# A change to a kernel

A Trainium2 kernel in raw Bass. Each change is traced through the code before it is run; then its result is given, and at the end why.

## The inputs

From the reference program:

~~~python
D_MODEL = 2048
BATCH = 1
SEQ = 256
DEPTH = 1
N_HEADS_MLA = 8
Q_LORA = 512
KV_LORA = 256
MLA_NOPE = 128
MLA_ROPE = 64
MLA_V = 128
MLA_QK = MLA_NOPE + MLA_ROPE
DIL_GROUPS = ((128, 1), (512, 4), (2048, 16))
N_DIL_GROUPS = len(DIL_GROUPS)
N_HEADS_DIL = 8
DIL_HEAD = 128
DIL_ROT = DIL_HEAD // 4
ROPE_THETA = 500000.0
D_FF = 5632
PLE_DIM = 256
EPS = 1e-6
Q_BLOCK = 128
NEG = -1e30
OFF_CQ = 0
OFF_CKV = OFF_CQ + Q_LORA
OFF_KR = OFF_CKV + KV_LORA
OFF_DIL = OFF_KR + MLA_ROPE
DIL_QKV = N_DIL_GROUPS * 3 * N_HEADS_DIL * DIL_HEAD
OFF_GATE = OFF_DIL + DIL_QKV
N_BRANCH = 2
D_IN = OFF_GATE + N_BRANCH * D_MODEL
kernel_name = "hybrid_mla_dilated_gated_macaron"
_drawn_inputs = setup_inputs
def setup_inputs(seed: int = 0) -> dict:
    key = jax.random.key(seed)
    ks = jax.random.split(key, 32)
    f32 = jnp.float32
    def nrm(k, shape, fan):
        return jax.random.normal(k, shape, f32) * fan ** -0.5
    def gain(k, shape):
        return 1.0 + 0.1 * jax.random.normal(k, shape, f32)
    Dp = DEPTH
    return {
        "x": jax.random.normal(ks[0], (BATCH, SEQ, D_MODEL), f32),
        "p": jax.random.normal(ks[1], (DEPTH, BATCH, SEQ, PLE_DIM), f32),
        "positions": jnp.arange(SEQ, dtype=jnp.int32)[None, :]
        + jax.random.randint(ks[2], (BATCH, 1), 0, 4096, dtype=jnp.int32),
        "g_ffn1": gain(ks[3], (Dp, D_MODEL)),
        "w1_gate": nrm(ks[4], (Dp, D_MODEL, D_FF), D_MODEL),
        "w1_up": nrm(ks[5], (Dp, D_MODEL, D_FF), D_MODEL),
        "w1_down": nrm(ks[6], (Dp, D_FF, D_MODEL), D_FF),
        "g_mix": gain(ks[7], (Dp, D_MODEL)),
        "w_in": nrm(ks[8], (Dp, D_MODEL, D_IN), D_MODEL),
        "g_cq": gain(ks[9], (Dp, Q_LORA)),
        "w_uq": nrm(ks[10], (Dp, Q_LORA, N_HEADS_MLA * MLA_QK), Q_LORA),
        "g_ckv": gain(ks[11], (Dp, KV_LORA)),
        "w_ukv": nrm(ks[12], (Dp, KV_LORA, N_HEADS_MLA * (MLA_NOPE + MLA_V)), KV_LORA),
        "g_q_mla": gain(ks[13], (Dp, MLA_QK)),
        "g_k_mla": gain(ks[14], (Dp, MLA_QK)),
        "g_q_dil": gain(ks[15], (Dp, N_DIL_GROUPS, DIL_HEAD)),
        "g_k_dil": gain(ks[16], (Dp, N_DIL_GROUPS, DIL_HEAD)),
        "w_br_mla": nrm(ks[17], (Dp, N_HEADS_MLA * MLA_V, D_MODEL), N_HEADS_MLA * MLA_V),
        "w_br_dil": nrm(ks[18], (Dp, N_HEADS_DIL * DIL_HEAD, D_MODEL), N_HEADS_DIL * DIL_HEAD),
        "w_o": nrm(ks[19], (Dp, D_MODEL, D_MODEL), D_MODEL),
        "g_ffn2": gain(ks[20], (Dp, D_MODEL)),
        "w2_gate": nrm(ks[21], (Dp, D_MODEL, D_FF), D_MODEL),
        "w2_up": nrm(ks[22], (Dp, D_MODEL, D_FF), D_MODEL),
        "w2_down": nrm(ks[23], (Dp, D_FF, D_MODEL), D_FF),
        "g_ple": gain(ks[24], (Dp, D_MODEL)),
        "w_ple_gate": nrm(ks[25], (Dp, D_MODEL, D_MODEL), D_MODEL),
        "w_ple_proj": nrm(ks[26], (Dp, PLE_DIM, D_MODEL), PLE_DIM),
    }
def setup_inputs(seed=0):
    import zlib
    import numpy as np
    out = dict(_drawn_inputs(seed))
    spreads = {}
    factors = {'g_cq': 6.361,
     'g_ckv': 4.235,
     'g_q_mla': 6.081,
     'g_k_mla': 6.695,
     'g_q_dil': 6.84,
     'g_k_dil': 7.211,
     'g_ple': 37.093,
     'g_ffn2': 3.411}
    for name, (base, spread) in spreads.items():
        noise = np.random.default_rng([zlib.crc32(name.encode()), seed]).standard_normal(out[name].shape)
        drawn = base * np.exp(spread * noise) if base else spread * noise
        out[name] = __import__('jax').numpy.asarray(drawn.astype(out[name].dtype))
    for name, factor in factors.items():
        out[name] = (out[name] * factor).astype(out[name].dtype)
    return out
~~~

## The kernel

This version passes the check below. Parts that the changes do not touch are left out, as marked.

~~~python
from contextlib import ExitStack
import concourse.bass as bass
from concourse import mybir
ALU = mybir.AluOpType
ACT = mybir.ActivationFunctionType
AX_X = mybir.AxisListType.X
F32 = mybir.dt.float32
F32R = mybir.dt.float32r
BF16 = mybir.dt.bfloat16
I32 = mybir.dt.int32
ds = bass.ds
P = 128
BANK = 512
SLOTS = 4
UNIT = 1024
EPS = 1e-6
PRIMED = 1
# ... lines 18 to 24 left out
        self.eng, self.sem, self.n, self.past = eng, sem, 0, 0
# ... lines 26 to 34 left out
def hybrid_layer(nc, out, x, p, positions, g_ffn1, w1_gate, w1_up, w1_down, g_mix, w_in, g_cq, w_uq,
# ... lines 36 to 38 left out
    _, S, D = x.shape
    FF = w1_gate.shape[2]
    PLE = p.shape[3]
    LQ, LKV = g_cq.shape[1], g_ckv.shape[1]
    QK = g_q_mla.shape[1]
    GROUPS, HD = g_q_dil.shape[1:]
    NOPE = HD
    ROPE = QK - NOPE
    H = w_br_dil.shape[1] // HD
# ... lines 48 to 51 left out
    T, KD, KF = S // P, D // P, FF // P
# ... lines 53 to 55 left out
    NG = LQ // P + LKV // P
    FFN_TURNS, FFN_BODY = FF // BANK, 2 * KD // 2
    MERGE_TURNS, MERGE_BODY = D // BANK, 2 * (KD // 2 + H // 2)
# ... lines 59 to 62 left out
    (U_GU1, U_DOWN1, U_LAT, U_V0, U_UQ, U_UKV, U_V1, U_QK, U_V2, U_MERGE, U_WO, U_GU2, U_DOWN2, U_PLE) = starts
    UNITS = sum(counts)
    assert all(n % SLOTS == 0 for n in counts)
    with ExitStack() as ctx:
        def sem(name):
            return ctx.enter_context(nc.semaphore(name))
        def sb(name, shape, dt=F32):
            return ctx.enter_context(nc.sbuf_tensor(name, shape, dt))
        ps = ctx.enter_context(nc.psum_tensor("ps", [P, 8, BANK], F32))
        flat = ps[:, :, :].rearrange("p b c -> p (b c)")
        def banks(b, width):
            return flat[:, b * BANK:b * BANK + width]
# ... lines 75 to 82 stand in the diff
        ident = sb("ident", [P, P])
        ones, early = sb("ones", [P, P]), sb("early", [P, 1])
        inv_row = sb("inv_row", [P, S])
        gcol = sb("gcol", [P, 4 * KD + NG + 2])
        gq_mla, gk_mla = sb("gq_mla", [P, QK]), sb("gk_mla", [P, QK])
        gq_dil, gk_dil = sb("gq_dil", [P, GROUPS, HD]), sb("gk_dil", [P, GROUPS, HD])
        m_mla = sb("m_mla", [P, 2 * P], BF16)
        m_dil = sb("m_dil", [P, GROUPS, 2 * P], BF16)
        sin, cos = sb("sin", [P, T, NF]), sb("cos", [P, T, NF])
# ... lines 92 to 94 left out
        def at(name, where, shape, dt=F32):
            size = 4
            for n in shape[1:]:
                size *= n
            assert where + size <= room, (name, where, size, room)
            return nc.alloc_sbuf_tensor_at(name, shape, dt, offset=base + where)
        KB = 1024
        aTh, aTl = at("aTh", 0, [P, KF, S], F32R), at("aTl", 44 * KB, [P, KF, S], F32R)
        sg, gs = at("sg", 88 * KB, [P, 4, S]), at("gs", 92 * KB, [P, 4, S])
        junk = at("junk", 88 * KB, [P, UNIT])
        diag = at("diag", 98 * KB, [P, T, P])
        grow_1, grow_rest = at("grow_1", 16 * KB, [KD, P]), at("grow_rest", 17 * KB, [3 * KD + NG + 2, P])
        angle, turns, freq = (at(n, 96 * KB + 256 * j, [P, NF]) for j, n in enumerate(("angle", "turns", "freq")))
        pos_i, pos_f = at("pos_i", 96 * KB + 768, [P, T], I32), at("pos_f", 96 * KB + 800, [P, T])
        q_tok, kv_tok = at("q_tok", 0, [P, T, H * QK]), at("kv_tok", 16 * KB, [P, T, H * (NOPE + HD)])
        cTh, cTl = at("cTh", 32 * KB, [P, NG, S], F32R), at("cTl", 38 * KB, [P, NG, S], F32R)
        nT = at("nT", 32 * KB, [P, H, 2, S])
        rh = at("rh", 48 * KB, [P, T, 2, H, ROPE])
        rT = at("rT", 56 * KB, [P, 2, H // 2, S])
        sq = at("sq", 56 * KB, [P, H * QK])
        tmpA, tmpB = at("tmpA", 62 * KB, [P, H, ROPE // 2]), at("tmpB", 63 * KB, [P, H, ROPE // 2])
# ... lines 116 to 129 stand in the diff
        p_tok = at("p_tok", 16 * KB, [P, T, PLE])
        pTh, pTl = at("pTh", 18 * KB, [P, PLE // P, S], F32R), at("pTl", 20 * KB, [P, PLE // P, S], F32R)
        raw_in = [sem(f"raw_in{j}") for j in range(SLOTS)]
        hi_ready, lo_ready = sem("hi_ready"), sem("lo_ready")
        unit_done = sem("unit_done")
        x_in = [sem(f"x_in{j}") for j in range(4)]
        ident_in, row1_in, rows_in, consts_in, gains_in, p_in = (
            sem(n) for n in ("ident_in", "row1_in", "rows_in", "consts_in", "gains_in", "p_in"))
        ones_ready, gains_turned, gcol_ready, angles_ready, tables_ready = (
            sem(n) for n in ("ones_ready", "gains_turned", "gcol_ready", "angles_ready", "tables_ready"))
# ... lines 140 to 147 stand in the diff
        uq_tok, ukv_tok, uq_tok_1, ukv_tok_1 = (sem(n) for n in ("uq_tok", "ukv_tok", "uq_tok_1", "ukv_tok_1"))
        mla_sq, mla_var, mla_dev, mla_inv, mla_scaled, q_rotated, mla_ready, mla_turned, rT_q, rT_k, nT_even, nT_odd = (
            sem(n) for n in ("mla_sq", "mla_var", "mla_dev", "mla_inv", "mla_scaled", "q_rotated", "mla_ready",
                             "mla_turned", "rT_q", "rT_k", "nT_even", "nT_odd"))
        dil_tok, dil_sq, dil_ss, dil_var, dil_dev, dil_ready, dil_turned, dil_T, dil_v = (
            sem(n) for n in ("dil_tok", "dil_sq", "dil_ss", "dil_var", "dil_dev", "dil_ready", "dil_turned",
                             "dil_T", "dil_v"))
# ... lines 155 to 162 stand in the diff
        dve_step = sem("dve_step")
        ssq = small[:, 0:4]
        var, dev, inv, nwt = (small[:, 4 + 2 * j:6 + 2 * j] for j in range(4))
        css, cvar, cdev, cinv, cnwt = (small[:, 12 + 4 * j:16 + 4 * j] for j in range(5))
        mss, mvar, mdev, minv, mnwt = (small[:, 32 + 32 * j:64 + 32 * j] for j in range(5))
        dss, dvar, ddev, dinv, dnwt = (small[:, 32 + 32 * j:48 + 32 * j] for j in range(5))
# ... lines 169 to 171 left out
        PAIRS = [r * KD // 2 + (NG // 2 if r >= 2 else 0) for r in range(4)]
# ... lines 173 to 175 left out
        def _(sp):
            def wide(n, j, w, k, c0, width=UNIT):
                sp.wait_ge(lo_ready, n - (SLOTS - 1))
                sp.dma_start(raw[:, j % SLOTS, 0:width], w[0, k * P:(k + 1) * P, ds(c0, width)])\
                  .then_inc(raw_in[j % SLOTS], 16)
            def square(n, j, w, k, c0, waits=1):
                if waits and not (isinstance(n, int) and n < SLOTS):
                    sp.wait_ge(lo_ready, n + waits - SLOTS)
                sp.dma_start(raw[:, j % SLOTS, :].rearrange("p (k c) -> p k c", k=2),
                             w[0, k * P:(k + 2) * P, ds(c0, BANK)].rearrange("(k p) c -> p k c", p=P))\
                  .then_inc(raw_in[j % SLOTS], 16)
# ... lines 187 to 190 left out
            def load_gains():
                r0 = 0
                for g in (g_mix, g_ffn2, g_ple, g_cq, g_ckv, g_q_mla[:, 0:NOPE], g_k_mla[:, 0:NOPE]):
                    n = g.shape[1] // P
                    sp.dma_start(grow_rest[r0:r0 + n, :], g[0].rearrange("(k p) -> k p", p=P)).then_inc(rows_in, 16)
# ... lines 196 to 277 left out
            for n in range(T * UNIT // BANK):
                t, c0 = n // (UNIT // BANK), UNIT + n % (UNIT // BANK) * BANK
                sp.wait_ge(out_ready, n + 1)
                sp.dma_start(out[0, t * P:(t + 1) * P, c0:c0 + BANK], res[:, t, c0:c0 + BANK]).then_inc(out_done, 16)
            sp.wait_ge(out_done, 6 * 16)
        @block.gpsimd
        def _(pool):
            for s in (gs_ready, am_ready, a_ready, res_ready, dil_turned, dil_T, dil_ready, gi_ready):
                pool.sem_inc(s, PRIMED)
            pool.memset(ones[:, :], 1.0).then_inc(ones_ready, 1)
        @block.tensor
        def _(pe):
            def wide_tile(j, t, k, hi, lo, b0, width, K):
# ... lines 291 to 293 left out
                for a, w, first, last in ((xh, wh, k == 0, False), (xh, wl, False, False), (xl, wh, False, k == K - 1)):
                    for m, (c, e) in enumerate(cols):
                        mm = pe.matmul(ps[:, b0 + 2 * t + m, 0:e - c], a, w[:, s, c:e], start=first, stop=last)
                return mm
            def wide_unit(n, j, k, hi, lo, b0, width, K):
                pe.wait_ge(lo_ready, n + 1)
                for t in range(T):
                    mm = wide_tile(j, t, k, hi, lo, b0, width, K)
                mm.then_inc(unit_done, 1)
            def square_unit(n, j, k, hi, lo, b0, K):
                pe.wait_ge(lo_ready, n + 1)
                s = j % SLOTS
                for kk in range(2):
                    for c in range(4):
                        w0 = kk * BANK + c * P
                        o, end = ps[:, b0 + c // 2, (c % 2) * S:(c % 2 + 1) * S], k + kk == K - 1
                        pe.matmul(o, wh[:, s, w0:w0 + P], hi[:, k + kk, :], start=(k + kk == 0 and c % 2 == 0),
                                  stop=False, skip_group_check=True)
                        pe.matmul(o, wh[:, s, w0:w0 + P], lo[:, k + kk, :], start=False, stop=False,
                                  skip_group_check=True)
# ... lines 314 to 319 stand in the diff
                        for t in range(T):
                            mm = pe.transpose(ps[:, b0 + n, s * S + t * P:s * S + (t + 1) * P],
                                              src[:, t, (2 * p + s) * P:(2 * p + s + 1) * P], ident[:, :])
                    mm.then_inc(turned, 1)
            LEFT, RIGHT = range(KD // 4), range(KD // 4, KD // 2)
            def entry(r, j):
                if j == 0 and r:
                    pe.wait_ge(tr_lo, 2 * PAIRS[r] + KD // 2)
                if j == 2:
                    if r == 0:
                        pe.wait_ge(x_in[2], 16)
                        pe.wait_ge(x_in[3], 16)
                        pe.wait_ge(tr_lo, KD // 2)
                    else:
                        pe.wait_ge(res_ready, PRIMED + 4 * r)
                    turn(res, RIGHT, 4)
                if j == 6:
                    pe.wait_ge(diag_ready, r + 1)
                    pe.wait_ge(tr_lo, 2 * PAIRS[r] + KD // 2 + 2)
                    pe.wait_ge(ones_ready, 1)
                    pe.matmul(ps[:, 4, 0:S], ones[:, :], diag[:, :, :].rearrange("p t c -> p (t c)"),
                              start=True, stop=True).then_inc(row_turned, 1)
            def gate_up(u0, f):
# ... lines 343 to 364 stand in the diff
                    for k in range(K):
                        if half == 0 and k == K - 4:
                            pe.wait_ge(ready, PRIMED + after)
                        if half == 1 and k == 6:
                            pe.wait_ge(res_ready, PRIMED + 4 * (r - 1) + 2)
                            turn(res, LEFT, 0)
                        wide_unit(u0 + half * K + k, k, k, hi, lo, 4 * half, UNIT, K)
            def score(first, u, scores, bank):
# ... lines 373 to 375 left out
                for c, keys, parts in scores(h, t):
                    for m, (q, k) in enumerate(parts):
                        mm = pe.matmul(flat[:, bank * BANK + c:bank * BANK + c + keys], q, k,
                                       start=(m == 0), stop=(m == len(parts) - 1))
                mm.then_inc(score_done, 1)
            def attention(first, scores, values, n_keys, prob, pT, score_bank, turned_bank, out_bank, between):
                def output(u):
# ... lines 383 to 387 left out
                    for m in range(n):
                        mm = pe.matmul(ps[:, out_bank + u % 2, 0:P], values(h, t, m), pT[:, m * P:(m + 1) * P],
                                       start=(m == 0), stop=(m == n - 1))
                    mm.then_inc(pv_done, 1)
                for u, (h, t) in enumerate(items):
# ... lines 393 to 397 left out
                    for m in range(n_keys * (t + 1)):
                        mm = pe.transpose(flat[:, turned_bank * BANK + m * P:turned_bank * BANK + (m + 1) * P],
# ... lines 400 to 439 left out
            def turn_heads(heads):
                for h in heads:
# ... lines 442 to 444 left out
                    for t in range(T):
                        mm = pe.transpose(ps[:, b, S + t * P:S + (t + 1) * P], kv_tok[:, t, c0:c0 + NOPE], ident[:, :])
                    mm.then_inc(mla_turned, 1)
            def mla_scores(h, t):
                q0, r0 = t * P, (h % 2) * ROPE
                keys = (t + 1) * P
# ... lines 451 to 454 left out
            for k in range(KD):
                if k == 10:
# ... lines 457 to 459 left out
                    for a in range(2):
                        for h2 in range(H // 2):
                            for t in range(T):
                                c0 = (h2 % 2) * S + t * P
                                mm = pe.transpose(ps[:, 4 + 2 * a + h2 // 2, c0:c0 + P],
# ... lines 465 to 490 left out
            def qk_pass(s, a, u0, at_last=None):
                for k in range(KD):
                    if k == KD - 1 and at_last:
                        at_last()
                    if k == 11:
                        pe.wait_ge(dil_ready, PRIMED + 2 * s)
                        for h in range(H):
                            for t in range(T):
                                c0 = (4 - 4 * a) * BANK + h * S + t * P
                                mm = pe.transpose(flat[:, c0:c0 + P], tok[:, t, h * HD:(h + 1) * HD], ident[:, :])
                        mm.then_inc(dil_turned, 1)
                    wide_unit(u0 + k, k, k, hTh, hTl, 4 * a, UNIT, KD)
            pe.wait_ge(o_lo, len(items))
            with pe.Fori(0, GROUPS - 1) as g:
                pe.wait_ge(dil_T, PRIMED + 4 * g)
                qk_pass(2 * g + 1, 1, U_QK + KD + g * (2 * KD))
                pe.wait_ge(dil_T, PRIMED + 4 * g + 2)
                qk_pass(2 * g + 2, 0, U_QK + 2 * KD + g * (2 * KD))
            last = 2 * GROUPS - 1
            pe.wait_ge(dil_T, PRIMED + 2 * last - 2)
            qk_pass(last, 1, U_QK + last * KD)
# ... lines 512 to 519 stand in the diff
            def first_scores():
                pe.wait_ge(dil_T, PRIMED + 4 * GROUPS)
                score(len(items), 0, dil_scores, 4)
            pe.wait_ge(dil_T, PRIMED + 2 * last)
            qk_pass(last + 1, 0, U_V2, first_scores)
            def first_gates(u):
                if u == 0:
                    pe.wait_ge(dil_v, 6)
                if u == KD // 2:
                    pe.wait_ge(gate_out, 1)
                square_unit(U_MERGE + u, u, 2 * (u % (KD // 2)), hTh, hTl, 2, KD)
            attention(len(items), dil_scores, dil_values, GROUPS, prob_d, pT_d, 4, 6, 0, first_gates)
            j = KD
            pe.wait_ge(masked, 2 * len(items))
            pe.wait_ge(pT_ready, 2 * len(items))
            for part, (hi, lo) in enumerate(((omh, oml), (odh, odl))):
                if part:
                    pe.wait_ge(o_lo, 2 * len(items))
                for k in range(0, H, 2):
                    square_unit(U_MERGE + j, j, k, hi, lo, 4 + 2 * part, H)
# ... lines 540 to 555 stand in the diff
            gate_up(U_GU2, 1)
            down(U_DOWN2, aTh, aTl, KF, 3, a_ready, 2 * FFN_TURNS - 1, 2 * FFN_TURNS)
            j = 0
            for h in range(2):
                if h:
                    pe.wait_ge(psig_ready, 2)
                for k in range(KD):
                    if h == 0:
                        entry(3, k)
                        if k % 2 == 0:
                            pe.wait_ge(tr_lo, 2 * PAIRS[3] + k + 2)
                        if k == 10:
                            pe.wait_ge(p_in, 16)
                            pe.wait_ge(tr_lo, 2 * PAIRS[3] + KD)
                            for t in range(T):
                                for c in range(PLE // P):
                                    mm = pe.transpose(ps[:, 5, c * S + t * P:c * S + (t + 1) * P],
                                                      p_tok[:, t, c * P:(c + 1) * P], ident[:, :])
                            mm.then_inc(p_turned, 1)
# ... lines 575 to 585 left out
            pe.wait_ge(lo_ready, UNITS)
            for t in range(T):
                for k in range(PLE // P):
                    mm = wide_tile(j + k, t, k, pTh, pTl, 4, UNIT, PLE // P)
                mm.then_inc(last_done, 1)
        @block.scalar
        def _(act):
# ... lines 593 to 596 left out
            def split(n, j):
# ... lines 598 to 600 left out
                if not first:
                    act.wait_ge(unit_done, n - (SLOTS - 1))
                act.activation(wh[:, j % SLOTS, :], raw[:, j % SLOTS, :], ACT.Copy).then_inc(hi_ready, 1)
            def ahead(n, j):
                split(n + SLOTS, j)
            def root(src, dst, ready, count, done):
                act.wait_ge(ready, count)
                act.activation(dst, src, ACT.Sqrt).then_inc(done, 1)
            def high(dst, g0, before, pairs, b0):
                for n, p in enumerate(pairs):
                    act.wait_ge(turned, before + p + 1)
                    for s in range(2):
                        k = 2 * p + s
                        act.activation(dst[:, k, :], ps[:, b0 + n, s * S:(s + 1) * S], ACT.Copy,
                                       scale=gcol[:, g0 + k:g0 + k + 1]).then_inc(tr_hi, 1)
            LEFT, RIGHT = range(KD // 4), range(KD // 4, KD // 2)
            def squares(r, half):
                for t in range(T):
# ... lines 619 to 621 left out
                    else:
                        act.wait_ge(res_ready, PRIMED + 4 * (r - 1) + 2 * half + t + 1)
# ... lines 624 to 627 left out
                                   accum_out=ssq[:, c:c + 1]).then_inc(ss_ready, 1)
            def entry(r, j):
                if j == 0:
                    squares(r, 1)
                if j == 1:
                    high(hTh, r * KD, PAIRS[r], RIGHT, 4)
# ... lines 634 to 657 stand in the diff
                        ahead(u0 + half * K + k, k)
                        if half == 0 and meanwhile:
                            meanwhile(k)
                        if half == 1 and k == 5:
                            squares(r, 0)
                        if half == 1 and k in (6, 8, 10, 12):
                            high(hTh, r * KD, PAIRS[r], LEFT[k // 2 - 3:k // 2 - 2], k // 2 - 3)
            def v_tile(g, b0):
                act.wait_ge(unit_done, (U_V0, U_V1, U_V2)[g] + KD)
                act.activation(vd[:, g, 0:UNIT], banks(b0, UNIT), ACT.Copy, scale=inv[:, 0:1]).then_inc(dil_v, 1)
# ... lines 668 to 727 left out
            for t in range(T):
                for a, (c0, c1) in enumerate(((0, LQ), (LQ, LQ + LKV), (LQ + LKV, LAT))):
                    total = css[:, 2 * t + a:2 * t + a + 1] if a < 2 else kss_m[:, t:t + 1]
                    src = flat[:, 2 * t * BANK + c0:2 * t * BANK + c1]
# ... lines 732 to 750 left out
            for k in range(KD):
# ... lines 752 to 761 left out
                if k in (3, 4, 5, 6):
# ... lines 763 to 765 left out
                    for h in range(H):
                        c = (a * T + t) * H + h
                        src, step = ((q_tok, QK), (kv_tok, NOPE + HD))[a]
# ... lines 769 to 785 left out
            def evict(s, a):
                act.wait_ge(dil_turned, PRIMED + s)
                for t in range(T):
                    act.activation(tok[:, t, :], banks(4 * a + 2 * t, UNIT), ACT.Copy, scale=inv[:, t:t + 1])\
                       .then_inc(dil_tok, 1)
                act.wait_ge(dil_tok, 2 * s + 2)
                for t in range(T):
                    act.activation(banks(4 * a + 2 * t, UNIT), tok[:, t, :], ACT.Square).then_inc(dil_sq, 1)
            def follow(s, a, g, k):
                if k == 2:
                    root(dvar, ddev, dil_var, s + 1, dil_dev)
# ... lines 797 to 804 stand in the diff
                    ahead(U_QK + KD + g * (2 * KD) + k, k)
                    follow(2 * g, 0, g, k)
                evict(2 * g + 1, 1)
                for k in range(KD):
                    ahead(U_QK + 2 * KD + g * (2 * KD) + k, k)
                    follow(2 * g + 1, 1, g, k)
                evict(2 * g + 2, 0)
            last = 2 * GROUPS - 1
# ... lines 813 to 824 left out
            def first_gates(u):
                ahead(U_MERGE + u, u)
                if u == KD // 2 - 1:
                    act.wait_ge(unit_done, U_MERGE + KD // 2)
                    act.activation(sg_first[:, :, :], quad(2), ACT.Copy).then_inc(gate_out, 1)
            attention(len(items), prob_d, pT_d, odh, GROUPS, SCALE_DIL, 6, 0, first_gates)
            def gate(n, dst):
                act.wait_ge(mgi_ready, n)
                act.activation(dst[:, :, :], dst[:, :, :], ACT.Sigmoid).then_inc(msig_ready, 1)
# ... lines 834 to 839 stand in the diff
                if j == KD:
                    gate(2, sg)
            merged(0)
            with act.Fori(1, MERGE_TURNS) as i:
                for j in range(MERGE_BODY):
# ... lines 845 to 851 stand in the diff
            gate_up(U_GU2, 1)
            down(U_DOWN2, KF, 3)
            act.wait_ge(unit_done, U_PLE)
            act.dma_start(p_tok[:, :, :], p[0, 0].rearrange("(t p) c -> p t c", p=P)).then_inc(p_in, 16)
            j = 0
            for h in range(2):
                for k in range(KD + PLE // P):
                    if U_PLE + j + SLOTS < UNITS:
# ... lines 860 to 862 left out
                    if h == 0 and k == 10:
                        act.wait_ge(p_turned, 1)
                        act.activation(pTh[:, :, :], ps[:, 5, :].rearrange("p (k s) -> p k s", s=S), ACT.Copy).then_inc(p_hi, 1)
                    if k == KD - 1:
                        act.wait_ge(unit_done, U_PLE + j + 1)
                        if h == 0:
                            act.wait_ge(inv_ready, 4)
                        for t in range(T):
                            if h:
                                act.wait_ge(res_ready, PRIMED + 12 + t + 1)
# ... lines 873 to 876 left out
        def _(dve):
            chain = Chain(dve, dve_step)
            def split(n, j):
                dve.wait_ge(hi_ready, n + 1)
                dve.tensor_tensor(wl[:, j % SLOTS, :], raw[:, j % SLOTS, :], wh[:, j % SLOTS, :].bitcast(F32),
                                  ALU.subtract).then_inc(lo_ready, 1)
# ... lines 883 to 890 left out
            def rest(dst, hi, g0, before, pairs, b0):
                for n, p in enumerate(pairs):
                    dve.wait_ge(tr_hi, 2 * (before + p) + 2)
                    for s in range(2):
                        k = 2 * p + s
                        dve.scalar_tensor_tensor(out=dst[:, k, :], in0=ps[:, b0 + n, s * S:(s + 1) * S],
                                                 scalar=gcol[:, g0 + k:g0 + k + 1], in1=hi[:, k, :].bitcast(F32),
                                                 op0=ALU.mult, op1=ALU.subtract).then_inc(tr_lo, 1)
            LEFT, RIGHT = range(KD // 4), range(KD // 4, KD // 2)
            def entry(r, j):
                if j == 1:
                    rest(hTl, hTh, r * KD, PAIRS[r], RIGHT, 4)
                if j == 2:
                    dve.wait_ge(ss_ready, 4 * r + 4)
                    chain(dve.tensor_tensor(var, ssq[:, 0:2], ssq[:, 2:4], ALU.add))
                    dve.tensor_scalar(var, var, 1.0 / D, EPS, ALU.mult, ALU.add).then_inc(var_ready, 1)
                    rsqrt(var, dev, inv, nwt, dev_ready, r + 1).then_inc(inv_ready, 1)
                    dve.wait_ge(inv_ready, r + 1)
                    for t in range(T):
                        ins = dve.tensor_scalar(diag[:, t, :], ident[:, :], inv[:, t:t + 1], None, ALU.mult)
                    ins.then_inc(diag_ready, 1)
                if j == 6:
                    dve.wait_ge(row_turned, r + 1)
                    dve.tensor_copy(inv_row[:, :], ps[:, 4, 0:S]).then_inc(row_ready, 1)
                    dve.wait_ge(row_ready, r + 1)
            rms4 = inv_row[:, :].unsqueeze(1).to_broadcast([P, 4, S])
            def gate_up(u0, f):
                def turn(i, j, n):
# ... lines 919 to 925 stand in the diff
                        dve.tensor_tensor(gs[:, :, :], gs[:, :, :], rms4, ALU.mult).then_inc(gs_ready, 1)
# ... lines 927 to 933 stand in the diff
                for j in range(FFN_BODY):
                    ahead(u0 + j, j)
                    entry(2 * f, j)
                    turn(0, j, u0 + j)
                with dve.Fori(1, FFN_TURNS) as i:
                    chain.enter(i - 1, 1)
                    for j in range(FFN_BODY):
                        ahead(u0 + i * FFN_BODY + j, j)
                        turn(i, j, u0 + i * FFN_BODY + j)
                    chain.leave(FFN_TURNS - 1)
            def down(u0, K, r, factor, meanwhile=None):
                for half in range(2):
                    for k in range(K):
                        if k == K - 1:
                            dve.wait_ge(unit_done, u0 + half * K + K)
                            for t in range(T):
                                part = res[:, t, half * UNIT:(half + 1) * UNIT]
                                dve.scalar_tensor_tensor(out=part, in0=banks(4 * half + 2 * t, UNIT), scalar=factor,
                                                         in1=part, op0=ALU.mult, op1=ALU.add).then_inc(res_ready, 1)
# ... lines 953 to 1169 left out
            def gate(n, b0, dst, units):
                dve.wait_ge(unit_done, units)
                dve.tensor_tensor(dst[:, :, :], quad(b0), rms4, ALU.mult).then_inc(mgi_ready, 1)
            attention(len(items), prob_d, dil_mask, odl, odh, GROUPS, SCALE_DIL, 4, 0,
                      lambda u: ahead(U_MERGE + u, u))
            dve.wait_ge(gate_out, 1)
            dve.tensor_tensor(sg_first[:, :, :], sg_first[:, :, :], rms4, ALU.mult).then_inc(mgi_ready, 1)
# ... lines 1177 to 1179 left out
            def product(n, b0, src, dst, units):
                dve.wait_ge(msig_ready, n)
                dve.wait_ge(unit_done, units)
                dve.tensor_tensor(dst[:, :, :], quad(b0), src[:, :, :], ALU.mult).then_inc(mprod_ready, 1)
            def merged(i):
                dve.wait_ge(mprod_ready, 2 * i + 2)
                dve.tensor_tensor(gs[:, :, :], gs[:, :, :], am[:, :, :], ALU.add).then_inc(m_sum, 1)
                dve.wait_ge(mh_ready, i + 1)
                dve.tensor_tensor(mTl[:, ds(i * 4, 4), :], gs[:, :, :],
                                  mTh[:, ds(i * 4, 4), :].bitcast(F32), ALU.subtract).then_inc(m_ready, 1)
            for j in range(KD, MERGE_BODY):
                ahead(U_MERGE + j, j)
                if j == KD + H // 2 - 1:
                    dve.wait_ge(pv_done, 2 * len(items))
                    product(1, 4, sg_first, gs, U_MERGE + j + 1)
                if j == MERGE_BODY - 1:
                    product(2, 6, sg, am, U_MERGE + j + 1)
            merged(0)
            with dve.Fori(1, MERGE_TURNS) as i:
# ... lines 1199 to 1211 stand in the diff
            down(U_DOWN2, KF, 3, 0.5)
            j = 0
            for h in range(2):
                for k in range(KD + PLE // P):
                    if U_PLE + j + SLOTS < UNITS:
                        ahead(U_PLE + j, j)
# ... lines 1218 to 1224 left out
                if h == 0:
                    dve.wait_ge(unit_done, U_PLE + j)
                    for t in range(T):
                        dve.wait_ge(psig_ready, t + 1)
                        part, dst = sgp[:, t, :], res[:, t, 0:UNIT]
                        dve.tensor_tensor(part, part, banks(4 + 2 * t, UNIT), ALU.mult).then_inc(psig_used, 1)
                        dve.wait_ge(psig_used, t + 1)
                        dve.tensor_tensor(dst, dst, part, ALU.add).then_inc(res_ready, 1)
            for t in range(T):
                dve.wait_ge(last_done, t + 1)
                dve.wait_ge(psig_ready, T + t + 1)
                for m in range(UNIT // BANK):
                    part = sgp[:, t, m * BANK:(m + 1) * BANK]
                    dst = res[:, t, UNIT + m * BANK:UNIT + (m + 1) * BANK]
                    dve.tensor_tensor(part, part, ps[:, 4 + 2 * t + m, :], ALU.mult).then_inc(last_used, 1)
                    dve.wait_ge(last_used, t * (UNIT // BANK) + m + 1)
                    dve.tensor_tensor(dst, dst, part, ALU.add).then_inc(out_ready, 1)
# ... lines 1242 to 1245 left out
    P, NEG, THETA = 128, -1e30, 500000.0
# ... lines 1247 to 1275 left out
~~~

## The check

Each version is built for the chip and then run in the instruction-level simulator with its race detector on. The run must end, and the outputs must be finite and agree with the reference within bounds. A version can fail by a data race, a semaphore race, a deadlock, NaN or inf, wrong values, a read of memory that it has not written, or a refusal by the build. The simulator fills memory that was never written with NaN and refuses most reads of bytes that still belong to an earlier tile.

## Change 1, to the kernel above

~~~diff
--- before.py
+++ after.py
@@ -75,8 +75,8 @@
         def quad(b):
             return banks(b, 4 * S).rearrange("p (c s) -> p c s", s=S)
         res = sb("res", [P, T, D])
-        hTh = sb("hTh", [P, KD, S], F32R)
-        hTl = sb("hTl", [P, KD, S], F32R)
+        hT = sb("hT", [P, KD, 2, S], F32R)
+        hTh, hTl = hT[:, :, 0, :], hT[:, :, 1, :]
         raw = sb("raw", [P, SLOTS, UNIT])
         wh = sb("wh", [P, SLOTS, UNIT], F32R)
         wl = sb("wl", [P, SLOTS, UNIT], F32R)
@@ -116,14 +116,17 @@
         k_rot = at("k_rot", 96 * KB, [P, T, ROPE])
         c_tok = at("c_tok", 88 * KB, [P, T, LAT])
         prob_m, pT_m = at("prob_m", 88 * KB, [P, 2, 2 * P]), at("pT_m", 90 * KB, [P, 2 * P])
-        omh, oml = at("omh", 0, [P, H, S], F32R), at("oml", 8 * KB, [P, H, S], F32R)
-        qT, kT = at("qT", 16 * KB, [P, GROUPS, H * S]), at("kT", 40 * KB, [P, GROUPS, H * S])
+        om = at("om", 0, [P, H, 2, S], F32R)
+        omh, oml = om[:, :, 0, :], om[:, :, 1, :]
+        qT, kT = at("qT", 16 * KB, [P, H, GROUPS, S]), at("kT", 40 * KB, [P, H, GROUPS, S])
         vd = at("vd", 64 * KB, [P, GROUPS, T * UNIT])
         tok = at("tok", 88 * KB, [P, T, UNIT])
         ropeA, ropeB = (at(n, 96 * KB + 512 * j, [P, H, ROT // 2]) for j, n in enumerate(("ropeA", "ropeB")))
         prob_d, pT_d = at("prob_d", 88 * KB, [P, 2, 6 * P]), at("pT_d", 94 * KB, [P, 6 * P])
+        apart = at("apart", 97 * KB, [P, 4, S])
         sg_first = at("sg_first", 97 * KB, [P, 4, S])
-        odh, odl = at("odh", 16 * KB, [P, H, S], F32R), at("odl", 40 * KB, [P, H, S], F32R)
+        od = at("od", 16 * KB, [P, H, 2, S], F32R)
+        odh, odl = od[:, :, 0, :], od[:, :, 1, :]
         mTh, mTl = at("mTh", 48 * KB, [P, KD, S], F32R), at("mTl", 64 * KB, [P, KD, S], F32R)
         am = at("am", 80 * KB, [P, 4, S])
         sgp = at("sgp", 0, [P, T, UNIT])
@@ -140,8 +143,8 @@
         ss_ready, var_ready, dev_ready, inv_ready = (sem(n) for n in ("ss_ready", "var_ready", "dev_ready", "inv_ready"))
         diag_ready, row_turned, row_ready = (sem(n) for n in ("diag_ready", "row_turned", "row_ready"))
         turned, tr_hi, tr_lo = sem("turned"), sem("tr_hi"), sem("tr_lo")
-        gi_ready, sig_ready, gs_ready, am_ready, ah_ready, a_ready = (
-            sem(n) for n in ("gi_ready", "sig_ready", "gs_ready", "am_ready", "ah_ready", "a_ready"))
+        third_out, third_in, gi_ready, sig_ready, gs_ready, am_ready, ah_ready, a_ready = (
+            sem(n) for n in ("third_out", "third_in", "gi_ready", "sig_ready", "gs_ready", "am_ready", "ah_ready", "a_ready"))
         res_ready = sem("res_ready")
         lat_tok, lat_ss, lat_var, lat_dev, lat_ready = (
             sem(n) for n in ("lat_tok", "lat_ss", "lat_var", "lat_dev", "lat_ready"))
@@ -155,8 +158,8 @@
         score_done, masked, exp_done, prob_ready, prob_turned, pT_ready, pv_done, o_hi, o_lo = (
             sem(n) for n in ("score_done", "masked", "exp_done", "prob_ready", "prob_turned", "pT_ready",
                              "pv_done", "o_hi", "o_lo"))
-        gate_out, mgi_ready, msig_ready, mprod_ready, m_sum, mh_ready, m_ready = (
-            sem(n) for n in ("gate_out", "mgi_ready", "msig_ready", "mprod_ready", "m_sum", "mh_ready", "m_ready"))
+        gate_out, m_third_out, m_third_in, mgi_ready, msig_ready, mprod_ready, m_sum, mh_ready, m_ready = (
+            sem(n) for n in ("gate_out", "m_third_out", "m_third_in", "mgi_ready", "msig_ready", "mprod_ready", "m_sum", "mh_ready", "m_ready"))
         p_turned, p_hi, p_lo, psig_ready, psig_used, last_done, last_used, out_ready, out_done = (
             sem(n) for n in ("p_turned", "p_hi", "p_lo", "psig_ready", "psig_used", "last_done", "last_used",
                              "out_ready", "out_done"))
@@ -314,6 +317,18 @@
                         mm = pe.matmul(o, wl[:, s, w0:w0 + P], hi[:, k + kk, :], start=False, stop=end,
                                        skip_group_check=True)
                 mm.then_inc(unit_done, 1)
+            def paired_unit(n, j, k, parts, b0, K):
+                pe.wait_ge(lo_ready, n + 1)
+                s = j % SLOTS
+                for kk in range(2):
+                    both = parts[:, k + kk, :, :].rearrange("p a s -> p (a s)")
+                    for c in range(4):
+                        w0, end = kk * BANK + c * P, k + kk == K - 1
+                        pe.matmul(ps[:, b0 + c, :], wh[:, s, w0:w0 + P], both, start=(k + kk == 0), stop=end,
+                                  skip_group_check=True)
+                        mm = pe.matmul(ps[:, b0 + c, 0:S], wl[:, s, w0:w0 + P], both[:, 0:S], start=False, stop=end,
+                                       skip_group_check=True)
+                mm.then_inc(unit_done, 1)
             def turn(src, pairs, b0):
                 for n, p in enumerate(pairs):
                     for s in range(2):
@@ -343,22 +358,23 @@
                 r = 2 * f
                 for j in range(KD // 2):
                     entry(r, j)
-                    if f == 0 and j == 4:
+                    pe.wait_ge(tr_lo, 2 * PAIRS[r] + 2 * j + 2)
+                    if f == 0 and j == KD // 2 - 1:
                         pe.wait_ge(rows_in, 16 * 7)
                         n = 3 * KD + NG + 2
-                        pe.transpose(ps[:, 3, 0:n], grow_rest[:, :], ident[0:n, 0:n]).then_inc(gains_turned, 1)
-                    pe.wait_ge(tr_lo, 2 * PAIRS[r] + 2 * j + 2)
-                    square_unit(u0 + j, j, 2 * j, hTh, hTl, 0, KD)
+                        pe.transpose(ps[:, 7, 0:n], grow_rest[:, :], ident[0:n, 0:n]).then_inc(gains_turned, 1)
+                    paired_unit(u0 + j, j, 2 * j, hT, 0, KD)
                 pe.wait_ge(row_ready, r + 1)
+                pe.wait_ge(gcol_ready, 2)
                 for j in range(KD // 2):
-                    square_unit(u0 + KD // 2 + j, j, 2 * j, hTh, hTl, 4, KD)
+                    paired_unit(u0 + KD // 2 + j, j, 2 * j, hT, 4, KD)
                 with pe.Fori(1, FFN_TURNS) as i:
                     pe.wait_ge(gi_ready, PRIMED + f * FFN_TURNS + i)
                     for j in range(KD // 2):
-                        square_unit(u0 + i * FFN_BODY + j, j, 2 * j, hTh, hTl, 0, KD)
+                        paired_unit(u0 + i * FFN_BODY + j, j, 2 * j, hT, 0, KD)
                     pe.wait_ge(am_ready, PRIMED + f * FFN_TURNS + i)
                     for j in range(KD // 2):
-                        square_unit(u0 + i * FFN_BODY + KD // 2 + j, j, 2 * j, hTh, hTl, 4, KD)
+                        paired_unit(u0 + i * FFN_BODY + KD // 2 + j, j, 2 * j, hT, 4, KD)
             def down(u0, hi, lo, K, r, ready, before, after):
                 pe.wait_ge(ready, PRIMED + before)
                 for half in range(2):
@@ -512,8 +528,7 @@
             def dil_scores(h, t):
                 keys = (t + 1) * P
                 for g in range(GROUPS):
-                    q0, k0 = h * S + t * P, h * S
-                    yield g * keys, keys, [(qT[:, g, q0:q0 + P], kT[:, g, k0:k0 + keys])]
+                    yield g * keys, keys, [(qT[:, h, g, t * P:(t + 1) * P], kT[:, h, g, 0:keys])]
             def dil_values(h, t, m):
                 g, tk = m // (t + 1), m % (t + 1)
                 return vd[:, g, tk * UNIT + h * HD:tk * UNIT + (h + 1) * HD]
@@ -540,16 +555,13 @@
                     j += 1
             with pe.Fori(1, MERGE_TURNS) as i:
                 j = 0
-                for part, (hi, lo, K, b0) in enumerate(((hTh, hTl, KD, 2), (omh, oml, H, 4),
-                                                        (hTh, hTl, KD, 0), (odh, odl, H, 6))):
-                    if part == 0:
-                        pe.wait_ge(mgi_ready, 2 * i)
-                    if part == 1:
-                        pe.wait_ge(mprod_ready, 2 * i - 1)
-                    if part == 3:
-                        pe.wait_ge(mprod_ready, 2 * i)
+                for part, (src, K) in enumerate(((hT, KD), (om, H), (hT, KD), (od, H))):
+                    if part % 2 == 0:
+                        pe.wait_ge(mgi_ready, 2 * i + part // 2)
+                    else:
+                        pe.wait_ge(mprod_ready, 2 * i + part // 2)
                     for k in range(0, K, 2):
-                        square_unit(U_MERGE + i * MERGE_BODY + j, j, k, hi, lo, b0, K)
+                        paired_unit(U_MERGE + i * MERGE_BODY + j, j, k, src, 4 * (part % 2), K)
                         j += 1
             pe.wait_ge(mgi_ready, 2 * MERGE_TURNS)
             down(U_WO, mTh, mTl, KD, 2, m_ready, MERGE_TURNS - 1 - PRIMED, MERGE_TURNS - PRIMED)
@@ -634,24 +646,31 @@
                 if j == 2:
                     root(var, dev, var_ready, r + 1, dev_ready)
             def gate_up(u0, f):
-                def turn(i, j):
+                def third(b0, n):
+                    act.wait_ge(unit_done, n)
+                    act.activation(sg[:, :, :], ps[:, b0:b0 + 4, S:2 * S], ACT.Copy).then_inc(third_out, 1)
+                def turn(i, j, n):
                     if j == KD // 2 - 1:
+                        act.wait_ge(am_ready, PRIMED + f * FFN_TURNS + i)
+                        third(0, n + 1)
                         act.wait_ge(gi_ready, PRIMED + f * FFN_TURNS + i + 1)
                         act.activation(sg[:, :, :], gs[:, :, :], ACT.Sigmoid).then_inc(sig_ready, 1)
                     if j == FFN_BODY - 1:
+                        act.wait_ge(gs_ready, PRIMED + f * FFN_TURNS + i + 1)
+                        third(4, n + 1)
                         act.wait_ge(am_ready, PRIMED + f * FFN_TURNS + i + 1)
                         act.activation(aTh[:, ds(i * 4, 4), :], gs[:, :, :], ACT.Copy).then_inc(ah_ready, 1)
                 for j in range(FFN_BODY):
                     ahead(u0 + j, j)
                     entry(2 * f, j)
-                    if f == 0 and j == 4:
+                    if f == 0 and j == KD // 2 - 2:
                         act.wait_ge(gains_turned, 2)
-                        act.activation(gcol[:, KD:], ps[:, 3, 0:3 * KD + NG + 2], ACT.Copy).then_inc(gcol_ready, 1)
-                    turn(0, j)
+                        act.activation(gcol[:, KD:], ps[:, 7, 0:3 * KD + NG + 2], ACT.Copy).then_inc(gcol_ready, 1)
+                    turn(0, j, u0 + j)
                 with act.Fori(1, FFN_TURNS) as i:
                     for j in range(FFN_BODY):
                         ahead(u0 + i * FFN_BODY + j, j)
-                        turn(i, j)
+                        turn(i, j, u0 + i * FFN_BODY + j)
             def down(u0, K, r, meanwhile=None):
                 for half in range(2):
                     for k in range(K):
@@ -797,8 +816,10 @@
                 if k == 11:
                     act.wait_ge(dil_turned, PRIMED + s + 1)
                     for e in range(2):
-                        act.activation((qT, kT)[a][:, ds(g, 1), e * UNIT:(e + 1) * UNIT].rearrange("p a c -> p (a c)"),
-                                       banks(4 * a + 2 * e, UNIT), ACT.Copy).then_inc(dil_T, 1)
+                        heads = slice(e * H // 2, (e + 1) * H // 2)
+                        act.activation((qT, kT)[a][:, heads, ds(g, 1), :].rearrange("p h a s -> p h (a s)"),
+                                       banks(4 * a + 2 * e, UNIT).rearrange("p (h s) -> p h s", s=S), ACT.Copy)\
+                           .then_inc(dil_T, 1)
             evict(0, 0)
             with act.Fori(0, GROUPS - 1) as g:
                 for k in range(KD):
@@ -834,6 +855,10 @@
             def merged(i):
                 act.wait_ge(m_sum, i + 1)
                 act.activation(mTh[:, ds(i * 4, 4), :], gs[:, :, :], ACT.Copy).then_inc(mh_ready, 1)
+            def third(b0, units, products):
+                act.wait_ge(unit_done, units)
+                act.wait_ge(mprod_ready, products)
+                act.activation(apart[:, :, :], ps[:, b0:b0 + 4, S:2 * S], ACT.Copy).then_inc(m_third_out, 1)
             gate(1, sg_first)
             for j in range(KD, MERGE_BODY):
                 ahead(U_MERGE + j, j)
@@ -845,7 +870,10 @@
                     ahead(U_MERGE + i * MERGE_BODY + j, j)
                     for a in range(2):
                         if j == a * (MERGE_BODY // 2) + KD // 2 - 1:
+                            third(0, U_MERGE + i * MERGE_BODY + j + 1, 2 * i + a)
                             gate(2 * i + a + 1, sg)
+                        if j == (a + 1) * (MERGE_BODY // 2) - 1:
+                            third(4, U_MERGE + i * MERGE_BODY + j + 1, 2 * i + a)
                     if j == MERGE_BODY - 1:
                         merged(i)
             down(U_WO, KD, 2)
@@ -919,7 +947,10 @@
                     if j == KD // 2 - 1:
                         dve.wait_ge(unit_done, n + 1)
                         dve.wait_ge(a_ready, PRIMED + f * FFN_TURNS + i)
-                        dve.tensor_tensor(gs[:, :, :], quad(0), rms4, ALU.mult).then_inc(gi_ready, 1)
+                        dve.wait_ge(third_out, 2 * (f * FFN_TURNS + i) + 1)
+                        dve.tensor_tensor(gs[:, :, :], ps[:, 0:4, 0:S], sg[:, :, :], ALU.add).then_inc(third_in, 1)
+                        dve.wait_ge(third_in, 2 * (f * FFN_TURNS + i) + 1)
+                        dve.tensor_tensor(gs[:, :, :], gs[:, :, :], rms4, ALU.mult).then_inc(gi_ready, 1)
                     if j == KD // 2:
                         dve.wait_ge(sig_ready, f * FFN_TURNS + i + 1)
                         chain(dve.tensor_tensor(gs[:, :, :], gs[:, :, :], sg[:, :, :], ALU.mult))
@@ -927,7 +958,10 @@
                     if j == FFN_BODY - 1:
                         dve.wait_ge(unit_done, n + 1)
                         dve.wait_ge(gs_ready, PRIMED + f * FFN_TURNS + i + 1)
-                        dve.tensor_tensor(gs[:, :, :], quad(4), gs[:, :, :], ALU.mult).then_inc(am_ready, 1)
+                        dve.wait_ge(third_out, 2 * (f * FFN_TURNS + i) + 2)
+                        dve.tensor_tensor(sg[:, :, :], ps[:, 4:8, 0:S], sg[:, :, :], ALU.add).then_inc(third_in, 1)
+                        dve.wait_ge(third_in, 2 * (f * FFN_TURNS + i) + 2)
+                        dve.tensor_tensor(gs[:, :, :], sg[:, :, :], gs[:, :, :], ALU.mult).then_inc(am_ready, 1)
                         dve.wait_ge(ah_ready, f * FFN_TURNS + i + 1)
                         dve.tensor_tensor(aTl[:, ds(i * 4, 4), :], gs[:, :, :],
                                           aTh[:, ds(i * 4, 4), :].bitcast(F32), ALU.subtract).then_inc(a_ready, 1)
@@ -1199,13 +1233,25 @@
                 for j in range(MERGE_BODY):
                     ahead(U_MERGE + i * MERGE_BODY + j, j)
                     for a in range(2):
+                        n = 4 * (i - 1) + 2 * a
                         if j == a * (MERGE_BODY // 2) + KD // 2 - 1:
                             dve.wait_ge(mprod_ready, 2 * i + a)
-                            gate(2 * i + a + 1, (2, 0)[a], sg, U_MERGE + i * MERGE_BODY + j + 1)
+                            dve.wait_ge(m_third_out, n + 1)
+                            dve.tensor_tensor(sg[:, :, :], ps[:, 0:4, 0:S], apart[:, :, :], ALU.add)\
+                               .then_inc(m_third_in, 1)
+                            dve.wait_ge(m_third_in, n + 1)
+                            dve.tensor_tensor(sg[:, :, :], sg[:, :, :], rms4, ALU.mult).then_inc(mgi_ready, 1)
                         if j == (a + 1) * (MERGE_BODY // 2) - 1:
                             if a == 0:
                                 dve.wait_ge(m_ready, i)
-                            product(2 * i + a + 1, (4, 6)[a], sg, (gs, am)[a], U_MERGE + i * MERGE_BODY + j + 1)
+                            dve.wait_ge(msig_ready, 2 * i + a + 1)
+                            dve.wait_ge(m_third_out, n + 2)
+                            dst = (gs, am)[a]
+                            dve.tensor_tensor(dst[:, :, :], ps[:, 4:8, 0:S], apart[:, :, :], ALU.add)\
+                               .then_inc(m_third_in, 1)
+                            dve.wait_ge(m_third_in, n + 2)
+                            dve.tensor_tensor(dst[:, :, :], dst[:, :, :], sg[:, :, :], ALU.mult)\
+                               .then_inc(mprod_ready, 1)
                 merged(i)
             down(U_WO, KD, 2, 1.0)
             gate_up(U_GU2, 1)
~~~

### Trace

1. The hunks, in order.
   - hTh/hTl become slices of hT [P,KD,2,S].
   - omh/oml become slices of om at 0. odh/odl become slices of od at 16 KB, 16 KB long. qT/kT become head-major. apart is added at 97 KB over sg_first.
   - Semaphores third_out, third_in, m_third_out and m_third_in are added.
   - paired_unit is added. PE gate_up uses banks 0-3 and 4-7, moves the gains transpose to bank 7 at j=7, and adds a gcol_ready wait.
   - dil_scores is re-indexed.
   - PE merge turns 1-3 use banks 0-3 and 4-7 with new waits.
   - ACT gate_up gains third(). The ACT qT/kT write is re-indexed. ACT merge gains third().
   - DVE gate_up and DVE merge each add two steps.

2. paired_unit. `both` merges [2,S] with contiguous strides into 512 fp32r columns, exactly one bank. For bank c the first matmul has start at k+kk=0 and covers all 512 columns. The second adds wl·hi on 0:S with start=False, where the bits are already set. Columns 0:S hold wh·hi+wl·hi and columns S:2S hold wh·lo: the same three products as square_unit. At the last k both matmuls carry stop, so the second follows a stop. The Trainium skill's PSUM page says last_mm has no observable effect, and skip_group_check=True is set.

3. Gate_up first turn, r=0. Unit 0 now writes banks 0-3 after only tr_lo ≥ 2. Does the LEFT half still sit there? Its first turn is in left-out lines. The old unit 0 already wrote banks 0 and 1 under the same wait. The printed wait `pe.wait_ge(tr_lo, KD // 2)` before `turn(res, RIGHT, 4)` fits LEFT being in banks 4-7 for r=0. For r=2, entry j=0 waits for all of LEFT, which frees banks 0-3. Nothing printed contradicts safety.

4. Gains transpose. At j=7, tr_lo ≥ 16 is waited first, so all RIGHT pairs in banks 4-7 have been read, bank 7 included. ACT at j=6 has run `ahead`, whose split of unit 10 needs unit_done 7. PE reaches the bank 7 transpose before unit 7, so ACT's wait for gains_turned 2 needs no unit that ACT still owes. The second half writes banks 4-7 after `row_ready` (bank 4 read) and `gcol_ready, 2` (bank 7 read). Banks 5 and 6 were covered by tr_lo.

5. Gate_up handshake on sg, turn i=0, f=0.
   - ACT j=7 waits am_ready ≥ 1 (the primer alone can meet it, since DVE's first am_ready comes later through third_out 2) and unit_done 8, then copies S:2S to sg, third_out=1.
   - DVE waits 1, adds into gs, third_in=1, waits, multiplies, gi_ready=2.
   - ACT's Sigmoid overwrites sg only after gi_ready=2, so DVE's read has ended.
   - DVE j=8 multiplies by sg through the chain, then increments gs_ready.
   - ACT j=15 waits gs_ready=2 before overwriting sg, third_out=2.
   - DVE adds into sg, waits third_in=2, multiplies, am_ready=2.

   At i=1 ACT waits am_ready 2 and third_out goes to 3 and 4. At i=10, f=1 the base is 2·21=42, so the values are 43 and 44. Two increments per turn match.

6. junk shares sg's bytes. Is the new early sg write ordered after squares(r,1)? unit_done 8 follows PE's diag_ready wait at j=6, and DVE set that after `ss_ready, 4 * r + 4`. This orders the two writes even across ACT's own pipeline.

7. PSUM reuse in gate_up. PE's i-th gate half waits gi_ready PRIMED+i, which follows the ACT copy and the DVE add. The up half waits am_ready likewise. ACT and DVE never read a bank together, because DVE waits for third_out. On leaving the loop, down writes banks 0-3 after a_ready of the previous turn only. Could the last gate still be unread? DVE at j=8 waits sig_ready, which follows gi_ready; if the unseen `ahead` runs SLOTS units in front, down's first split is at j=12, later than that, and unit 0 of down needs its lo_ready. The old banks 0-1 relied on the same order. Half 1 follows `pe.wait_ge(ready, PRIMED + after)`.

8. od over qT. od holds head h at bytes 2048h to 2048h+2047 from 16 KB. qT holds head h at 3072h. In 1 KB slots, od writes 2h and 2h+1, owned by qT heads floor(2h/3) and floor((2h+1)/3), never above h. Does (0,0) destroy queries of (0,1)? It writes bytes 0-511 and 1024-1535, which are t=0 queries of groups 0 and 1; t=1 queries start at 512 and 1536. Head 1 hits slot 2 (head 0, group 2) and slot 3 (head 1, group 0), again at its own t. Head 7 hits slots 14 and 15, heads 4 and 5. With heads ascending, those scores precede pv_done on PE. The definition of items is left out; no printed line makes heads descend. kT is no longer overwritten at all.

9. qT/kT write. Destination [P,4,(1·S)] and source banks as (h s) both are [P,4,256]. e=0 covers heads 0-3 and e=1 heads 4-7, the same h·S column order as PE's transposes. dil_scores reads [h, g, t] and [h, g, 0:keys], which agrees.

10. om over q_tok (0-12 KB). Head 2's output now reaches 4-6 KB, q_tok t=0 heads 5-7. Are those turned by then? The old head 0 low part at 8-9 KB already overlapped t=1 heads 2 and 3, and head 1 heads 4 and 5. The call sites of turn_heads are left out; the names nT_even and nT_odd suggest two batches, but no printed line places them. It is not counted as a fault.

11. Merge, i=1. PE part 0 (banks 0-3) waits mgi_ready 2: both turn-0 gates in banks 2-3 were read, and banks 0-1 were freed by o_lo 2·len. Part 1 (banks 4-7) waits mprod_ready 2: both products read. Part 2 waits mgi 3, part 3 waits mprod 3. ACT j=7 waits mprod 2, so sg_first is dead before apart is written. DVE waits m_third_out 1, adds to sg, m_third_in 1, multiplies, mgi=3. ACT's gate(3) waits mgi 3, so the j=11 copy over apart follows its read. DVE j=11 takes m_third_out 2 and gives mprod 3. ACT j=19 waits mprod 3 before rewriting apart. n is 0,2 then 4,6, ending 8,10: four increments per turn match.

12. Removed waits. DVE's unit_done waits in merge turns 1-3 are gone, but m_third_out follows ACT's `unit_done` wait, so the order carries. The mprod wait before sg is rewritten and `m_ready, i` before gs both remain. WO half 0 follows `mgi_ready, 2 * MERGE_TURNS`; half 1 follows the m_ready wait at K-4.

13. Operands. Each DVE add has one PSUM input and one SBUF input, fp32 throughout; ACT reads PSUM and writes SBUF. No cycle appears: every new ACT wait is met by an earlier DVE step of the same or the previous turn.

14. Weighing. No fault is established. The riskiest access is od written over live qT; the closing fact is the slot arithmetic together with pv_done after the score in PE order, given ascending heads. The unseen LEFT bank at r=0 and the turn_heads placement leave some doubt. The forecast is a pass.

Verdict before the run: it passes the check (chance of passing: 82 in 100).

### Result

The version passed the check.

## Why change 1 passed

A near version failed with a data race:

~~~text
RaceCondition: Single-core race (core 0)
WRITE(od_87) without proper synchronization with prior op READ(qT_77) which is PE instruction #6418, but this WRITE is only synchronized with PE instructions through #6393.
Prior Instruction I-6290 :  PE Matmult wait:S[masked]>=22 out=[dt.float32@ps_set+2048:[[4096, 128], [1, 128]]] in=[dt.float32@kT_78_set+768:[[6144, 128], [1, 128]], dt.float32@qT_77_set+768:[[6144, 128], [1, 128]]] start_tensor_calc=True stop_tensor_calc=True tile_size=(128, 128) tile_position=(0, 0) 
[cut]
~~~

From that version to this one:

~~~diff
--- before.py
+++ after.py
@@ -119,5 +119,5 @@
         om = at("om", 0, [P, H, 2, S], F32R)
         omh, oml = om[:, :, 0, :], om[:, :, 1, :]
-        qT, kT = at("qT", 16 * KB, [P, GROUPS, H * S]), at("kT", 40 * KB, [P, GROUPS, H * S])
+        qT, kT = at("qT", 16 * KB, [P, H, GROUPS, S]), at("kT", 40 * KB, [P, H, GROUPS, S])
         vd = at("vd", 64 * KB, [P, GROUPS, T * UNIT])
         tok = at("tok", 88 * KB, [P, T, UNIT])
@@ -529,6 +529,5 @@
                 keys = (t + 1) * P
                 for g in range(GROUPS):
-                    q0, k0 = h * S + t * P, h * S
-                    yield g * keys, keys, [(qT[:, g, q0:q0 + P], kT[:, g, k0:k0 + keys])]
+                    yield g * keys, keys, [(qT[:, h, g, t * P:(t + 1) * P], kT[:, h, g, 0:keys])]
             def dil_values(h, t, m):
                 g, tk = m // (t + 1), m % (t + 1)
@@ -818,6 +817,8 @@
                     act.wait_ge(dil_turned, PRIMED + s + 1)
                     for e in range(2):
-                        act.activation((qT, kT)[a][:, ds(g, 1), e * UNIT:(e + 1) * UNIT].rearrange("p a c -> p (a c)"),
-                                       banks(4 * a + 2 * e, UNIT), ACT.Copy).then_inc(dil_T, 1)
+                        heads = slice(e * H // 2, (e + 1) * H // 2)
+                        act.activation((qT, kT)[a][:, heads, ds(g, 1), :].rearrange("p h a s -> p h (a s)"),
+                                       banks(4 * a + 2 * e, UNIT).rearrange("p (h s) -> p h s", s=S), ACT.Copy)\
+                           .then_inc(dil_T, 1)
             evict(0, 0)
             with act.Fori(0, GROUPS - 1) as g:
~~~

The easiest place to break was `od` over `qT`, both at 16 KB. Head h of `od` fills 1 KB slots 2h and 2h+1. With `qT` as `[P, H, GROUPS, S]`, those slots belong to heads floor(2h/3) and floor((2h+1)/3), never above h, and each write hits the same t half. With ascending items, only queries already scored are overwritten.

The near version kept `[P, GROUPS, H * S]`, where slots 2h and 2h+1 of the first 8 KB are group 0 of heads 2h and 2h+1. Head 1's output therefore lands on heads 2 and 3, and the writer's wait did not cover head 3's scores. The message fits: `qT_77_set+768`, with row step 6144 elements, is head 3, t=0, group 0, and `wait:S[masked]>=22` is 16+6, item 6, which is (3,0) in h-then-t order. The pair is likely the low half of head 1 (`od` elements 768 to 895) against I-6290. The WRITE was ordered with PE only through #6393, while the read is #6418.

The deciding rule is the code's own: a write over an operand that another engine still reads must follow its last read by a semaphore chain. The race detector enforces it. The three differing hunks move layout, score read and ACT write together. Chip behaviour was not run.

The trace in hindsight. The forecast was right. Step 8 decided it: its slot arithmetic is the difference from the near version, and its numbers recount.

One phrase there is false: "kT is no longer overwritten at all". `mTh` at 48 KB, 16 KB long, still covers `kT`'s 48 to 64 KB; only `od` no longer reaches `kT`. Step 13's "every new ACT wait is met by an earlier DVE step" is also too wide: the `unit_done` waits in both `third` helpers are met by PE.

Step 8 rested on the left-out order of items; `masked` 22 at head 3, t=0 supports ascending heads. Step 3 rested on the unseen bank of LEFT at r=0, and step 10 on the unseen `turn_heads` calls. The pass settles both doubts for the simulator only. Steps 5, 7 and 11 recount correctly, including 43 and 44 at the last FFN turn and n ending at 8, 10.

To carry over. When a repacked output overlays a live operand, map each output's bytes to the head and token half they now hit, and check that those reads come earlier in the item order and are covered by the writer's wait.
